# Rescheduling of the weight-chunk splitting around SiLU, product and activation split in the mixture-of-experts loop, on the scalar, vector and tensor engines

A Trainium2 kernel in raw Bass, reviewed for correctness before it was run.

## The reference

~~~python
import jax, jax.numpy as jnp
from jax import lax
import numpy as np
D_MODEL = 1024
BATCH = 1
SEQ = 256
DEPTH = 2
MEM_LEN = 256
BLK = 128
ROPE_THETA = 10000.0
EPS = 1e-6
NEG_INF = -1e30
A_HEADS = 8
A_KV_HEADS = 2
A_HEAD_DIM = 64
A_WINDOW = 128
B_HEADS = 8
B_Q_RANK = 256
B_KV_RANK = 128
B_NOPE = 64
B_ROPE = 32
B_V = 64
M_HEADS = 4
M_HEAD_DIM = 128
D_FF = 3584
N_EXPERTS = 8
TOP_K = 2
N_BRANCHES = 3
BRANCH_WIDTH = 512
IN_SIZES = (A_HEADS * A_HEAD_DIM,
            A_KV_HEADS * A_HEAD_DIM,
            A_KV_HEADS * A_HEAD_DIM,
            B_Q_RANK,
            B_KV_RANK,
            B_ROPE,
            M_HEADS * M_HEAD_DIM,
            N_BRANCHES * D_MODEL)
IN_WIDTH = 512 + 128 + 128 + 256 + 128 + 32 + 512 + 3 * 1024
kernel_name = "hybrid_gated_swa_mla_mem_moe_encoder"
def rms_norm(x, g):
    xf = x.astype(jnp.float32)
    y = xf * lax.rsqrt(jnp.mean(xf * xf, axis=-1, keepdims=True) + EPS)
    return (y * g.astype(jnp.float32)).astype(x.dtype)
def rotary(x, pos):
    d = x.shape[-1]
    half = d // 2
    inv_freq = jnp.power(jnp.float32(ROPE_THETA), -jnp.arange(half, dtype=jnp.float32) * (2.0 / d))
    ang = pos.astype(jnp.float32)[:, :, None, None] * inv_freq
    cos, sin = jnp.cos(ang), jnp.sin(ang)
    xf = x.astype(jnp.float32)
    x1, x2 = xf[..., :half], xf[..., half:]
    return jnp.concatenate([x1 * cos - x2 * sin, x2 * cos + x1 * sin], axis=-1).astype(x.dtype)
def window_gqa(q, k, v, sink):
    b, s_len = q.shape[0], q.shape[1]
    nb = s_len // BLK
    grp = A_HEADS // A_KV_HEADS
    qb = q.reshape(b, nb, BLK, A_KV_HEADS, grp, A_HEAD_DIM)
    def band(t):
        tp = jnp.pad(t, ((0, 0), (BLK, BLK), (0, 0), (0, 0))).reshape(b, nb + 2, BLK, A_KV_HEADS, A_HEAD_DIM)
        return jnp.concatenate([tp[:, :-2], tp[:, 1:-1], tp[:, 2:]], axis=2)
    kw, vw = band(k), band(v)
    rel = jnp.arange(3 * BLK)[None, :] - BLK - jnp.arange(BLK)[:, None]
    k_abs = (jnp.arange(nb)[:, None] - 1) * BLK + jnp.arange(3 * BLK)[None, :]
    mask = (jnp.abs(rel) <= A_WINDOW)[None] & ((k_abs >= 0) & (k_abs < s_len))[:, None, :]
    sc = jnp.einsum('bnqkgd,bnjkd->bkgnqj', qb, kw, preferred_element_type=jnp.float32) * (A_HEAD_DIM ** -0.5)
    sc = jnp.where(mask, sc, NEG_INF)
    sk = sink.astype(jnp.float32).reshape(1, A_KV_HEADS, grp, 1, 1, 1)
    m = jnp.maximum(sc.max(axis=-1, keepdims=True), sk)
    e = jnp.exp(sc - m)
    p = e / (e.sum(axis=-1, keepdims=True) + jnp.exp(sk - m))
    o = jnp.einsum('bkgnqj,bnjkd->bnqkgd', p.astype(v.dtype), vw)
    return o.reshape(b, s_len, A_HEADS * A_HEAD_DIM)
def latent_attention(c_q, c_kv, k_rope_raw, pos, g_q, w_uq, g_kv, w_ukv):
    b, s_len = c_q.shape[0], c_q.shape[1]
    q = (rms_norm(c_q, g_q) @ w_uq).reshape(b, s_len, B_HEADS, B_NOPE + B_ROPE)
    q_nope, q_rope = q[..., :B_NOPE], rotary(q[..., B_NOPE:], pos)
    kv = (rms_norm(c_kv, g_kv) @ w_ukv).reshape(b, s_len, B_HEADS, B_NOPE + B_V)
    k_nope, v = kv[..., :B_NOPE], kv[..., B_NOPE:]
    k_rope = rotary(k_rope_raw[:, :, None, :], pos)[:, :, 0]
    scale = (B_NOPE + B_ROPE) ** -0.5
    nb = s_len // BLK
    def to_blocks(t):
        return jnp.moveaxis(t.reshape(b, nb, BLK, *t.shape[2:]), 1, 0)
    def attend(blk):
        qn, qr = blk
        sc = (jnp.einsum('bqhd,bkhd->bhqk', qn, k_nope, preferred_element_type=jnp.float32)
              + jnp.einsum('bqhd,bkd->bhqk', qr, k_rope, preferred_element_type=jnp.float32)) * scale
        p = jax.nn.softmax(sc, axis=-1)
        return jnp.einsum('bhqk,bkhd->bqhd', p.astype(v.dtype), v)
    o = lax.map(attend, (to_blocks(q_nope), to_blocks(q_rope)))
    return jnp.moveaxis(o, 0, 1).reshape(b, s_len, B_HEADS * B_V)
def memory_attention(q_flat, mem_n, w_kv):
    b, s_len = q_flat.shape[0], q_flat.shape[1]
    n_mem = mem_n.shape[1]
    kv = (mem_n @ w_kv).reshape(b, n_mem, 2, M_HEADS, M_HEAD_DIM)
    k, v = kv[:, :, 0], kv[:, :, 1]
    q = q_flat.reshape(b, s_len, M_HEADS, M_HEAD_DIM)
    sc = jnp.einsum('bqhd,bkhd->bhqk', q, k, preferred_element_type=jnp.float32) * (M_HEAD_DIM ** -0.5)
    p = jax.nn.softmax(sc, axis=-1)
    o = jnp.einsum('bhqk,bkhd->bqhd', p.astype(v.dtype), v)
    return o.reshape(b, s_len, M_HEADS * M_HEAD_DIM)
def swiglu(h, w_gate, w_up, w_down):
    return (jax.nn.silu(h @ w_gate) * (h @ w_up)) @ w_down
def moe_swiglu(h, w_router, w_gate, w_up, w_down):
    b, s_len, d = h.shape
    n_tok = b * s_len
    n_asg = n_tok * TOP_K
    ht = h.reshape(n_tok, d)
    logits = jnp.matmul(ht, w_router, preferred_element_type=jnp.float32)
    top_v, top_i = lax.top_k(logits, TOP_K)
    top_w = jax.nn.softmax(top_v, axis=-1)
    flat_e = top_i.reshape(n_asg)
    flat_tok = jnp.repeat(jnp.arange(n_tok, dtype=jnp.int32), TOP_K)
    flat_w = top_w.reshape(n_asg)
    order = jnp.argsort(flat_e)
    sorted_e = flat_e[order]
    counts = jnp.bincount(flat_e, length=N_EXPERTS)
    padded = (counts + BLK - 1) // BLK * BLK
    start = jnp.cumsum(counts) - counts
    pad_end = jnp.cumsum(padded)
    pad_start = pad_end - padded
    dest = pad_start[sorted_e] + jnp.arange(n_asg) - start[sorted_e]
    n_slots = n_asg + N_EXPERTS * BLK
    n_blk = n_slots // BLK
    tok_buf = jnp.full((n_slots,), n_tok, jnp.int32).at[dest].set(flat_tok[order])
    w_buf = jnp.zeros((n_slots,), jnp.float32).at[dest].set(flat_w[order])
    blk_e = jnp.minimum(jnp.searchsorted(pad_end, jnp.arange(n_blk) * BLK, side='right'), N_EXPERTS - 1)
    h_pad = jnp.concatenate([ht, jnp.zeros((1, d), ht.dtype)], axis=0)
    def expert_block(args):
        tok, wt, e = args
        xb = h_pad[tok]
        y = (jax.nn.silu(xb @ w_gate[e]) * (xb @ w_up[e])) @ w_down[e]
        return y * wt[:, None].astype(h.dtype)
    y = lax.map(expert_block, (tok_buf.reshape(n_blk, BLK), w_buf.reshape(n_blk, BLK), blk_e))
    out = jnp.zeros((n_tok + 1, d), h.dtype).at[tok_buf].add(y.reshape(n_slots, d))
    return out[:n_tok].reshape(b, s_len, d)
def setup_inputs(seed: int = 0) -> dict:
    key = jax.random.key(seed)
    ks = jax.random.split(key, 24)
    n_dense = (DEPTH + 1) // 2
    n_moe = DEPTH // 2
    def w(k, shape, fan_in):
        return jax.random.normal(k, shape, jnp.float32) * (fan_in ** -0.5)
    def gain(k, shape):
        return 1.0 + 0.02 * jax.random.normal(k, shape, jnp.float32)
    x = jax.random.normal(ks[0], (BATCH, SEQ, D_MODEL), jnp.float32)
    mem = jax.random.normal(ks[1], (BATCH, MEM_LEN, D_MODEL), jnp.float32)
    positions = (jax.random.randint(ks[2], (BATCH, 1), 0, SEQ, dtype=jnp.int32)
                 + jnp.arange(SEQ, dtype=jnp.int32)[None, :])
    return {
        "x": x,
        "mem": mem,
        "positions": positions,
        "g_mix": gain(ks[3], (DEPTH, D_MODEL)),
        "w_in": w(ks[4], (DEPTH, D_MODEL, IN_WIDTH), D_MODEL),
        "g_q_lat": gain(ks[5], (DEPTH, B_Q_RANK)),
        "w_uq": w(ks[6], (DEPTH, B_Q_RANK, B_HEADS * (B_NOPE + B_ROPE)), B_Q_RANK),
        "g_kv_lat": gain(ks[7], (DEPTH, B_KV_RANK)),
        "w_ukv": w(ks[8], (DEPTH, B_KV_RANK, B_HEADS * (B_NOPE + B_V)), B_KV_RANK),
        "sink": 0.5 * jax.random.normal(ks[9], (DEPTH, A_HEADS), jnp.float32),
        "w_mem_kv": w(ks[10], (DEPTH, D_MODEL, 2 * M_HEADS * M_HEAD_DIM), D_MODEL),
        "w_branch": w(ks[11], (DEPTH, N_BRANCHES, BRANCH_WIDTH, D_MODEL), BRANCH_WIDTH),
        "w_out": w(ks[12], (DEPTH, D_MODEL, D_MODEL), D_MODEL),
        "g_ffn": gain(ks[13], (DEPTH, D_MODEL)),
        "w_gate_dense": w(ks[14], (n_dense, D_MODEL, D_FF), D_MODEL),
        "w_up_dense": w(ks[15], (n_dense, D_MODEL, D_FF), D_MODEL),
        "w_down_dense": w(ks[16], (n_dense, D_FF, D_MODEL), D_FF),
        "w_router": w(ks[17], (n_moe, D_MODEL, N_EXPERTS), D_MODEL),
        "w_gate_exp": w(ks[18], (n_moe, N_EXPERTS, D_MODEL, D_FF), D_MODEL),
        "w_up_exp": w(ks[19], (n_moe, N_EXPERTS, D_MODEL, D_FF), D_MODEL),
        "w_down_exp": w(ks[20], (n_moe, N_EXPERTS, D_FF, D_MODEL), D_FF),
        "g_mem": gain(ks[21], (D_MODEL,)),
        "g_final": gain(ks[22], (D_MODEL,)),
    }
def reference(x, mem, positions, g_mix, w_in, g_q_lat, w_uq, g_kv_lat, w_ukv, sink, w_mem_kv,
              w_branch, w_out, g_ffn, w_gate_dense, w_up_dense, w_down_dense, w_router,
              w_gate_exp, w_up_exp, w_down_exp, g_mem, g_final):
    b, s_len, _ = x.shape
    mem_n = rms_norm(mem, g_mem)
    split_points = [int(p) for p in np.cumsum(IN_SIZES)[:-1]]
    for l in range(DEPTH):
        h = rms_norm(x, g_mix[l])
        qa, ka, va, cq, ckv, kr, qm, gates = jnp.split(h @ w_in[l], split_points, axis=-1)
        y_a = window_gqa(rotary(qa.reshape(b, s_len, A_HEADS, A_HEAD_DIM), positions),
                         rotary(ka.reshape(b, s_len, A_KV_HEADS, A_HEAD_DIM), positions),
                         va.reshape(b, s_len, A_KV_HEADS, A_HEAD_DIM), sink[l])
        y_b = latent_attention(cq, ckv, kr, positions, g_q_lat[l], w_uq[l], g_kv_lat[l], w_ukv[l])
        y_m = memory_attention(qm, mem_n, w_mem_kv[l])
        g = jax.nn.sigmoid(gates.astype(jnp.float32)).astype(x.dtype).reshape(b, s_len, N_BRANCHES, D_MODEL)
        mixed = (g[:, :, 0] * (y_a @ w_branch[l, 0])
                 + g[:, :, 1] * (y_b @ w_branch[l, 1])
                 + g[:, :, 2] * (y_m @ w_branch[l, 2]))
        x = x + mixed @ w_out[l]
        h = rms_norm(x, g_ffn[l])
        if l % 2 == 0:
            i = l // 2
            x = x + swiglu(h, w_gate_dense[i], w_up_dense[i], w_down_dense[i])
        else:
            i = l // 2
            x = x + moe_swiglu(h, w_router[i], w_gate_exp[i], w_up_exp[i], w_down_exp[i])
    return rms_norm(x, g_final)
_drawn_inputs = setup_inputs
def setup_inputs(seed=0):
    import zlib
    import numpy as np
    out = dict(_drawn_inputs(seed))
    spreads = {}
    factors = {'g_mix': 8.0,
     'g_q_lat': 8.0,
     'g_kv_lat': 3.746,
     'sink': 8.0,
     'g_mem': 8.0,
     'g_final': 7.991,
     'g_ffn': 3.373}
    for name, (base, spread) in spreads.items():
        noise = np.random.default_rng([zlib.crc32(name.encode()), seed]).standard_normal(out[name].shape)
        drawn = base * np.exp(spread * noise) if base else spread * noise
        out[name] = __import__('jax').numpy.asarray(drawn.astype(out[name].dtype))
    for name, factor in factors.items():
        out[name] = (out[name] * factor).astype(out[name].dtype)
    return out
~~~

## The kernel before

This version passed the check below.

Parts that the change does not touch are left out, as marked.

~~~python
from contextlib import ExitStack
import concourse.bass as bass
from concourse import mybir
F32 = mybir.dt.float32
F32R = mybir.dt.float32r
I32 = mybir.dt.int32
U32 = mybir.dt.uint32
ALU = mybir.AluOpType
ACT = mybir.ActivationFunctionType
AX = mybir.AxisListType
P = 128
TOK = 256
NT = TOK // P
D = 1024
KD = D // P
DEPTH = 2
A_HEADS, A_KV, A_DIM = 8, 2, 64
B_HEADS, B_NOPE, B_ROPE, B_V = 8, 64, 32, 64
B_QK = B_NOPE + B_ROPE
Q_RANK, KV_RANK = 256, 128
M_HEADS, M_DIM = 4, 128
D_FF = 3584
FF_GROUP = 512
GROUPS = D_FF // FF_GROUP
EXPERTS = 8
SLOTS = 128
BRANCHES = 3
EPS = 1e-6
MASKED = -1e30
THETA = 10000.0
COL_QA = 0
COL_KVCQ = A_HEADS * A_DIM
COL_CKVKR = COL_KVCQ + 2 * A_KV * A_DIM + Q_RANK
COL_QM = COL_CKVKR + KV_RANK + B_ROPE
COL_GATES = COL_QM + M_HEADS * M_DIM
CHUNK = 1024
RAW = 6
DEEP = 12
SPLIT = 4
FFN_CHUNKS = 3 * GROUPS * 4
PAIR_CHUNKS = 24
assert FFN_CHUNKS % DEEP == 0 and FFN_CHUNKS % SPLIT == 0
assert PAIR_CHUNKS % RAW == 0 and PAIR_CHUNKS % SPLIT == 0
TWO_PI_HI = 6.28125
TWO_PI_MID = 0.0019350051879882812
TWO_PI_LO = 3.01991598196e-07
ROUND = 12582912.0
PI_BELOW = 3.1415925
class Tally:
# ... lines 50 to 70 left out
    def last(self, name, key):
        base, per, times = self.events[name, key]
        return base + (times - 1) * per
    def before(self, name, key, it=0):
        return self.after(name, key, it) - 1
def mixer_chunks(l):
    return ([("qa", l, c) for c in range(4)] + [("kvcq", l, c) for c in range(4)]
# ... lines 78 to 81 left out
            + [("out", l, n, c) for part in range(2) for n in range(2) for c in (2 * part, 2 * part + 1)])
def group_order():
    steps = [("GU", 0)]
    for g in range(1, GROUPS):
        steps += [("GU", g), ("D", g - 1)]
    return steps + [("D", GROUPS - 1)]
def group_chunks(tag, kind, g):
    if kind == "GU":
        return [(tag, "G", g, c) for c in range(4)] + [(tag, "U", g, c) for c in range(4)]
    return [(tag, "D", g, c) for c in range(4)]
def build_tally():
    tl = Tally()
    areas, full_by, free_by, prior, latest = {}, {}, {}, {}, {}
    def psum(key, area, full=None, free=None):
# ... lines 96 to 99 left out
        if free is None:
            free = (f"psum_free{area}", key)
            tl.add(*free)
        full_by[key], free_by[key] = full, free
# ... lines 104 to 129 left out
    for l in range(DEPTH):
# ... lines 131 to 172 left out
        if l == 0:
            def dense_step(kind, g, tag):
                last_chunk = chunks(group_chunks(tag, kind, g))
                if kind == "GU":
                    for name in ("silu_done", "act_ready", "hi_copied", "act_split"):
                        tl.add(name, (tag, g))
                    psum((tag, "G", g), 0, ("chunk", (tag, "G", g, 3)), ("silu_done", (tag, g)))
                    psum((tag, "U", g), 1, last_chunk, ("act_ready", (tag, g)))
                return last_chunk
            dense_step("GU", 0, "dense")
            tl.enter_loop()
            for tag, kind, g in dense_pair():
# ... lines 185 to 190 left out
        else:
            psum(("router",), 2)
            tl.add("turns_ready", "turns")
            psum(("rank",), 3, free=("turns_ready", "turns"))
            psum(("zero",), 2)
            tl.add("routed", "first")
            split(("gather", "first"), 3)
            experts_from[0] = tl.count["chunk"]
            tl.enter_loop()
            tl.add("routed", "onehot_w")
            tl.add("routed", "onehot")
            for kind, g in group_order():
                last_chunk = chunks(group_chunks("moe", kind, g))
                if kind == "GU":
                    tl.add("silu_done", ("moe", g))
                    tl.add("act_ready", ("moe", g))
                    psum(("moe", "GU", g), 0, last_chunk, ("act_ready", ("moe", g)))
                    if g == 0:
                        for t in range(NT):
                            tl.add("x_added", ("scatter", t))
                            psum(("scatter", t), (3, 2)[t], free=("x_added", ("scatter", t)))
                        split(("moe", "T", 0), 1)
                    if g == 1:
                        psum(("T_back",), 1)
                elif g + 1 < GROUPS:
                    split(("moe", "T", g + 1), 1)
                    if g + 1 == GROUPS - 1:
                        split(("gather", "next"), 3)
            tl.leave_loop(EXPERTS)
    return tl, areas, full_by, free_by, prior, tiles
def dense_pair():
    return [("pair", "GU", 1), ("pair", "D", 0), ("pair", "GU", 2), ("pair", "D", 1)]
def attention_units():
    return [("A", j) for j in range(4)] + [("B", j) for j in range(4)] + [("M", j) for j in range(2)]
def y_place(u):
    kind, j = attention_units()[u]
    return {"A": (j, 1), "B": (4 + j, 1), "M": (8 + 2 * j, 2)}[kind]
def attention_steps():
    gates = [(g, c) for g in range(6) for c in range(4)]
    n = len(attention_units())
    steps = []
    for u in range(n + 2):
        step = []
        if u < n:
            step.append(("QK", u))
        if gates:
            step.append(("gate", gates.pop(0)))
        if u >= 2:
            step.append(("PV", u - 2))
        if 1 <= u <= n:
            step.append(("T", u - 1))
        if gates:
            step.append(("gate", gates.pop(0)))
        steps.append(step)
    assert not gates
    return steps
def trunk_kernel(nc, A, inv_freq, out):
    tl, areas, full_by, free_by, prior, tiles = build_tally()
    units = attention_units()
    with ExitStack() as ctx:
        def sem(name):
            return ctx.enter_context(nc.semaphore(name))
        def sb_in(scope):
            return lambda name, shape, dt=F32: scope.enter_context(nc.sbuf_tensor(name, shape, dt))
        sb = sb_in(ctx)
        raw = [sb(f"raw{i}", [P, CHUNK]) for i in range(RAW)]
        whi = [sb(f"whi{i}", [P, CHUNK], F32R) for i in range(SPLIT)]
        wlo = [sb(f"wlo{i}", [P, CHUNK], F32R) for i in range(SPLIT)]
        x = sb("x", [P, NT, D])
        gain = sb("gain", [P, D])
# ... lines 261 to 378 left out
        ps = [ctx.enter_context(nc.psum_tensor(f"ps{a}", [P, CHUNK], F32)) for a in range(4)]
# ... lines 380 to 384 left out
        psum_full = [sem(f"psum_full{a}") for a in range(4)]
        psum_free = [sem(f"psum_free{a}") for a in range(4)]
        hi_copied = sem("hi_copied")
        mem_loaded = sem("mem_loaded")
# ... lines 389 to 443 left out
        def wait_free_in_loop(eng, key, it):
            a = areas[key]
            eng.wait_ge(psum_free[a], tl.before(f"psum_free{a}", key, it))
        def wait_read(eng, key, it=0):
            name, event = free_by[key]
# ... lines 449 to 527 left out
        DENSE_TURNS = (GROUPS - 1) // 2
# ... lines 529 to 618 left out
        def _(eng):
            s = nc.scalar
            def hi_of(key, it=0):
# ... lines 622 to 625 left out
                if not isinstance(it, int) or n >= SPLIT:
                    eng.wait_ge(chunk_used, chunk_no(key, it) - SPLIT + 1)
                s.activation(whi[n % SPLIT][:, 0:w], raw[tile(key)][:, 0:w], ACT.Copy).then_inc(chunk_hi, 1)
            def copy_hi(key, dst, src, it=0):
                wait_full(eng, key, it)
                s.activation(dst, src, ACT.Copy).then_inc(hi_copied, 1)
            def copy_out(key, dst, src, it=0):
                wait_full(eng, key, it)
                a = areas[key]
                s.activation(dst, src, ACT.Copy).then_inc(psum_free[a], 1)
            def squares(src, added=None):
                for half in range(2):
# ... lines 638 to 673 left out
            for l in range(DEPTH):
                todo = mixer_chunks(l)
                done = [2 if l == 0 else 0]
                def ahead(key, more=3):
                    upto = min(len(todo), todo.index(key) + 1 + more)
                    for k in todo[done[0]:upto]:
                        hi_of(k)
                    done[0] = max(done[0], upto)
                ahead(("qa", l, 0))
                if l:
# ... lines 684 to 722 left out
                def exps(u):
                    kind, j = units[u]
                    eng.wait_ge(max_ready, l * len(units) + u + 1)
                    if kind == "A":
                        for q in range(4):
# ... lines 728 to 763 left out
                for g in range(6):
                    eng.wait_ge(psum_free[3], tl.after("psum_free3", ("gate", l, g)))
                    part = gates[:, 4 * g:4 * g + 4, :]
                    s.activation(part, part, ACT.Sigmoid).then_inc(gates_ready, 1)
# ... lines 768 to 780 left out
                if l == 0:
                    for key in dense_first[2:SPLIT]:
                        hi_of(key)
                transposed(("hT", 2 * l + 1))
                if l == 0:
                    def dense_silu(tag, g, it=0):
                        wait_full(eng, (tag, "G", g), it)
                        if tag == "pair":
                            eng.wait_ge(act_ready, tl.before("act_ready", (tag, g), it))
                        s.activation(silu[:, :, :], ps[0][:, :].rearrange("p (a n) -> p a n", a=4),
                                     ACT.Silu).then_inc(silu_done, 1)
                    def dense_hi(tag, g, pair, it=0):
                        eng.wait_ge(act_ready, tl.after("act_ready", (tag, g), it))
                        s.activation(actT_hi[pair][:, :, :], act[:, :, :], ACT.Copy).then_inc(hi_copied, 1)
                    for key in dense_first[SPLIT:7]:
                        hi_of(key)
                    dense_silu("dense", 0)
                    hi_of(dense_first[7])
                    dense_hi("dense", 0, 0)
                    with s.Fori(0, DENSE_TURNS) as it:
                        for tag, kind, g in dense_pair():
                            keys = group_chunks(tag, kind, g)
                            if kind == "GU":
                                for key in keys[0:7]:
                                    hi_of(key, it)
                                dense_silu(tag, g, it)
                                hi_of(keys[7], it)
                            else:
                                for key in keys[0:3]:
                                    hi_of(key, it)
                                dense_hi(tag, g + 1, (g + 1) % 2, it)
                                hi_of(keys[3], it)
                    for key in dense_last:
                        hi_of(key)
            eng.wait_ge(router_loaded, 16)
            s.activation(wr_hi[:, :, :], wr[:, :, :], ACT.Copy).then_inc(wr_hi_ready, 1)
            eng.wait_ge(diff_ready, 1)
            s.activation(pair_e[:, :], pair_d[:, :], ACT.Exp).then_inc(ratio_ready, 1)
            copy_hi(("gather", "first"), xg_hi[:, :, :].rearrange("p k n -> p (k n)"), ps[3][:, :])
            wait_full(eng, ("zero",))
            eng.wait_ge(turns_ready, 1)
            turns = s.value_load(turns_i[0:1, 0:1], min_val=EXPERTS, max_val=2 * EXPERTS)
            with s.Fori(0, turns) as e:
                todo_m = list(moe_loop)
                def more(n):
                    for key in todo_m[0:n]:
                        hi_of(key, e)
                    del todo_m[0:n]
                def moe_silu(g):
                    wait_full(eng, ("moe", "GU", g), e)
                    if g:
                        eng.wait_ge(act_ready, tl.after("act_ready", ("moe", g - 1), e))
                    s.activation(silu_m[:, :], ps[0][:, 0:FF_GROUP], ACT.Silu).then_inc(silu_done, 1)
                def moe_hi(g):
                    key = ("moe", "T", g)
                    wait_full(eng, key, e)
                    s.activation(actm_hi[g % 2][:, :, :], ps[1][:, 0:FF_GROUP].rearrange("p (a n) -> p a n", a=4),
                                 ACT.Copy).then_inc(hi_copied, 1)
                more(4)
                eng.wait_ge(chunk_used, chunk_no(moe_loop[0], e))
                s.activation(y_sb[:, :], ps[2][:, :], ACT.Copy).then_inc(y_copied, 1)
                more(6)
                moe_silu(0)
                moe_hi(0)
                for g in range(1, GROUPS):
                    more(8)
                    moe_silu(g)
                    more(4)
                    moe_hi(g)
                copy_hi(("gather", "next"), xg_hi[:, :, :].rearrange("p k n -> p (k n)"), ps[3][:, :], e)
                more(len(todo_m))
            eng.wait_ge(chunk_used, chunk_no(moe_loop[0], turns))
            s.activation(y_sb[:, :], ps[2][:, :], ACT.Copy).then_inc(y_copied, 1)
            for half in range(2):
                for t in range(NT):
                    eng.wait_ge(x_added, tl.after("x_added", ("scatter", t), turns))
                    cols = slice(512 * half, 512 * (half + 1))
                    s.activation(junk[:, t, cols], x[:, t, cols], ACT.Square,
                                 accum_out=sumsq[:, half, t:t + 1]).then_inc(sumsq_ready, 1)
        @block.vector
        def _(eng):
            v = nc.vector
            steps = [0]
            def step(ins):
                steps[0] += 1
                ins.then_inc(dve_step, 1)
                eng.wait_ge(dve_step, steps[0])
            def lo_of(key, it=0):
                n = slot(key)
                w = chunk_width(key)
                eng.wait_ge(chunk_hi, chunk_no(key, it) + 1)
                v.tensor_tensor(wlo[n % SPLIT][:, 0:w], raw[tile(key)][:, 0:w], whi[n % SPLIT][:, 0:w].bitcast(F32),
                                ALU.subtract).then_inc(chunk_split, 1)
            def rest(key, lo, src, hi, it=0):
                eng.wait_ge(hi_copied, tl.after("hi_copied", key, it))
                v.tensor_tensor(lo, src, hi.bitcast(F32), ALU.subtract).then_inc(psum_free[areas[key]], 1)
            def norm(n, src, dst):
                eng.wait_ge(sumsq_ready, 2 * NT * (n + 1))
                step(v.tensor_tensor(meansq[:, :], sumsq[:, 0, :], sumsq[:, 1, :], ALU.add))
                v.tensor_scalar(meansq[:, :], meansq[:, :], 1.0 / D, EPS, ALU.mult, ALU.add).then_inc(meansq_ready, 1)
                eng.wait_ge(rstd_ready, n + 1)
# ... lines 882 to 913 left out
            seq = opening + mixer_chunks(0)[0:2]
            for key in seq[0:SPLIT]:
                lo_of(key)
            seq = seq[SPLIT:]
            eng.wait_ge(small_loaded, 16 * (NT + 1 + 3 * DEPTH))
            step(v.tensor_copy(pos_f[:, :], pos_i[:, :]))
            for t in range(NT):
                step(v.tensor_scalar(ang[:, 2, t, :], freqs[:, :], pos_f[:, t:t + 1], None, ALU.mult))
            for out_i, quarter in ((0, 0.0), (1, 0.25)):
# ... lines 923 to 934 left out
                step(v.tensor_tensor(r, r, k, ALU.add))
                v.tensor_scalar(r, r, PI_BELOW, -PI_BELOW, ALU.min, ALU.max).then_inc(angles_ready, 1)
            for l in range(DEPTH):
                for key in seq[0:5]:
# ... lines 939 to 945 left out
                wait_full(eng, key)
                v.tensor_copy(vM[:, l, :, :].rearrange("p t n -> p (t n)"), area(key)[:, :]).then_inc(psum_free[3], 1)
                for key in seq[0:2]:
                    lo_of(key)
# ... lines 950 to 956 left out
            for l in range(DEPTH):
                todo = mixer_chunks(l)
                done = [2 if l == 0 else 0]
                def ahead(key, more=3):
                    upto = min(len(todo), todo.index(key) + 1 + more)
                    for k in todo[done[0]:upto]:
                        lo_of(k)
                    done[0] = max(done[0], upto)
                ahead(("qa", l, 0))
                if l:
# ... lines 967 to 1017 left out
                wait_full(eng, key)
                v.tensor_copy(vB[:, :, :].rearrange("p t n -> p (t n)"), area(key)[:, :]).then_inc(psum_free[3], 1)
                key = ("T_qb", l, 1)
                wait_full(eng, key)
                v.tensor_copy(qBT[:, 4:8, :].rearrange("p h n -> p (h n)"), area(key)[0:B_QK, :]).then_inc(psum_free[1], 1)
                def maxima(u):
                    kind, j = units[u]
                    key = ("S", l, u)
                    wait_full(eng, key)
                    if kind == "A":
                        if u >= 2:
                            wait_full(eng, ("pT", l, u - 2))
                        v.scalar_tensor_tensor(probs[:, u % 2, :, :, :].rearrange("p h t n -> p h (t n)"),
                                               area(key)[:, :].rearrange("p (h n) -> p h n", h=2), A_DIM ** -0.5,
                                               mask[:, :, :].rearrange("p t n -> p (t n)").unsqueeze(1).to_broadcast([P, 2, NT * TOK]),
                                               ALU.mult, ALU.add).then_inc(psum_free[0], 1)
                        wait_read(eng, key)
                        step(v.tensor_reduce(row_max[:, :], probs[:, u % 2, :, :, :].rearrange("p h t n -> p (h t) n"),
                                             AX.X, ALU.max))
                        both = sink[:, l, 2 * j:2 * j + 2].unsqueeze(2).to_broadcast([P, 2, NT])
                        m22 = row_max[:, :].rearrange("p (h t) -> p h t", h=2)
                        step(v.tensor_tensor(m22, m22, both, ALU.max))
                        step(v.tensor_scalar(neg_max[:, :], row_max[:, :], -1.0, None, ALU.mult))
                        v.tensor_tensor(sink_arg[:, :].rearrange("p (h t) -> p h t", h=2),
                                        neg_max[:, :].rearrange("p (h t) -> p h t", h=2), both,
                                        ALU.add).then_inc(max_ready, 1)
                    else:
                        scale = (B_QK if kind == "B" else M_DIM) ** -0.5
                        step(v.tensor_reduce(row_max[:, :], area(key)[:, :].rearrange("p (q n) -> p q n", q=4),
                                             AX.X, ALU.max))
                        v.tensor_scalar(neg_max[:, :], row_max[:, :], -scale, None, ALU.mult).then_inc(max_ready, 1)
                def normalise(u):
# ... lines 1050 to 1057 left out
                for n_step, st in enumerate(attention_steps()):
                    if 1 <= n_step <= len(units):
                        normalise(n_step - 1)
                    for kind, n in st:
# ... lines 1062 to 1070 left out
                for h in range(2):
                    for i in range(BRANCHES):
# ... lines 1073 to 1080 left out
                        v.tensor_tensor(dst[:, :, :], area(key)[:, :].rearrange("p (a n) -> p a n", a=4),
                                        gates[:, 4 * g:4 * g + 4, :], ALU.mult).then_inc(psum_free[areas[key]], 1)
                        wait_read(eng, key)
                        if i == 1:
# ... lines 1085 to 1103 left out
                if l == 0:
                    for key in dense_first[2:SPLIT]:
                        lo_of(key)
                transposed(("hT", 2 * l + 1))
                if l == 0:
# ... lines 1109 to 1113 left out
                    def act_rest(tag, g, pair, it=0):
                        eng.wait_ge(hi_copied, tl.after("hi_copied", (tag, g), it))
                        v.tensor_tensor(actT_lo[pair][:, :, :], act[:, :, :], actT_hi[pair][:, :, :].bitcast(F32),
                                        ALU.subtract).then_inc(act_split, 1)
                    for key in dense_first[SPLIT:]:
                        lo_of(key)
                    product("dense", 0)
                    act_rest("dense", 0, 0)
                    with v.Fori(0, DENSE_TURNS) as it:
                        for tag, kind, g in dense_pair():
                            keys = group_chunks(tag, kind, g)
                            if kind == "GU":
                                for key in keys:
                                    lo_of(key, it)
                            else:
                                for key in keys[0:3]:
                                    lo_of(key, it)
                                eng.wait_ge(act_split, tl.before("act_split", (tag, g + 1), it))
                                product(tag, g + 1, it)
                                act_rest(tag, g + 1, (g + 1) % 2, it)
# ... lines 1134 to 1142 left out
            eng.wait_ge(routing_constants, 7)
            v.tensor_copy(logits[:, :, :], ps[2][:, :].rearrange("p (t n) -> p t n", t=NT)[:, :, 0:EXPERTS]).then_inc(psum_free[2], 1)
            wait_read(eng, ("router",))
            for t in range(NT):
                step(v.max(top8[:, t, :], logits[:, t, :]))
                step(v.max_index(top_i[:, t, :], top8[:, t, :], logits[:, t, :]))
            step(v.tensor_copy(top_f[:, :, :], top_i[:, :, :]))
# ... lines 1150 to 1163 left out
            for t in range(NT):
                step(v.tensor_scalar(logits[:, t, :], ps[3][:, EXPERTS * t:EXPERTS * (t + 1)], 1.0, None, ALU.add))
                step(v.tensor_tensor(logits[:, t, :], logits[:, t, :], routed[:, t, :], ALU.mult))
                for turn in range(2):
                    part = route[:, EXPERTS * turn:EXPERTS * (turn + 1), :]
                    step(v.tensor_scalar(part[:, :, t], logits[:, t, :], float(1 + SLOTS * turn), None, ALU.subtract))
                    step(v.tensor_copy(part[:, :, 2 + t], route_w[:, t, :]))
            step(v.tensor_reduce(most[:, :], ps[3][:, NT * EXPERTS:(NT + 1) * EXPERTS], AX.X, ALU.max))
            step(v.tensor_scalar(turns_f[:, :], most[:, :], SLOTS + 0.5, float(EXPERTS), ALU.is_gt, ALU.mult))
            step(v.tensor_scalar(turns_f[:, :], turns_f[:, :], float(EXPERTS), None, ALU.add))
            v.tensor_copy(turns_i[:, :], turns_f[:, :]).then_inc(turns_ready, 1)
            eng.wait_ge(turns_ready, 1)
            turns = v.value_load(turns_i[0:1, 0:1], min_val=EXPERTS, max_val=2 * EXPERTS)
            def slots_of(e, tile_, name, dst, weights):
                v.tensor_copy(tile_[:, :], route[:, bass.ds(e, 1), :].rearrange("p a b -> p (a b)")).then_inc(picked, 1)
                eng.wait_ge(picked, name)
                for t in range(NT):
                    if weights:
                        ins = v.tensor_scalar(dst[:, t, :], iotaS[:, :], tile_[:, t:t + 1], tile_[:, 2 + t:3 + t],
                                              ALU.is_equal, ALU.mult)
                    else:
                        ins = v.tensor_scalar(dst[:, t, :], iotaS[:, :], tile_[:, t:t + 1], None, ALU.is_equal)
                ins.then_inc(routed_sem, 1)
            step(v.tensor_copy(cur_next[:, :], route[:, 0, :]))
            for t in range(NT):
                ins = v.tensor_scalar(onehot[:, t, :], iotaS[:, :], cur_next[:, t:t + 1], None, ALU.is_equal)
            ins.then_inc(routed_sem, 1)
            rest(("gather", "first"), xg_lo[:, :, :].rearrange("p k n -> p (k n)"), ps[3][:, :],
                 xg_hi[:, :, :].rearrange("p k n -> p (k n)"))
            def add_scattered(e):
                for t in range(NT):
                    key = ("scatter", t)
                    wait_full(eng, key, e)
                    v.tensor_tensor(x[:, t, :], area(key)[:, :], x[:, t, :], ALU.add).then_inc(x_added, 1)
            with v.Fori(0, turns) as e:
                todo_m = list(moe_loop)
                def more(n):
                    for key in todo_m[0:n]:
                        lo_of(key, e)
                    del todo_m[0:n]
                def moe_product(g):
                    eng.wait_ge(silu_done, tl.after("silu_done", ("moe", g), e))
                    if g:
                        wait_full(eng, ("moe", "T", g - 1), e)
                    v.tensor_tensor(act_m[:, :], ps[0][:, FF_GROUP:], silu_m[:, :], ALU.mult).then_inc(act_ready, 1)
                def moe_rest(g):
                    rest(("moe", "T", g), actm_lo[g % 2][:, :, :],
                         ps[1][:, 0:FF_GROUP].rearrange("p (a n) -> p a n", a=4), actm_hi[g % 2][:, :, :], e)
                more(10)
                moe_product(0)
                add_scattered(e)
                moe_rest(0)
                slots_of(e, cur, e * 2 + 1, onehot_w, True)
                slots_of(e + 1, cur_next, e * 2 + 2, onehot, False)
                for g in range(1, GROUPS):
                    more(8)
                    moe_product(g)
                    if g == 1:
                        wait_full(eng, ("T_back",), e)
                        v.tensor_copy(back[:, :], ps[1][:, 0:TOK]).then_inc(psum_free[1], 1)
                    more(4)
                    moe_rest(g)
                rest(("gather", "next"), xg_lo[:, :, :].rearrange("p k n -> p (k n)"), ps[3][:, :],
                     xg_hi[:, :, :].rearrange("p k n -> p (k n)"), e)
                more(len(todo_m))
            add_scattered(turns)
            norm(5, x, normed)
        @block.tensor
        def _(pe):
            mm = nc.tensor.matmul
            def three(o, w_hi, w_lo, a_hi, a_lo, start, stop, stationary):
                for i, (w, a) in enumerate(((w_hi, a_hi), (w_hi, a_lo), (w_lo, a_hi))):
                    lhsT, rhs = (w, a) if stationary else (a, w)
                    ins = mm(o, lhsT, rhs, start=start and i == 0, stop=stop and i == 2, skip_group_check=True)
                return ins
            def wait_chunk(key, it=0):
                pe.wait_ge(chunk_split, chunk_no(key, it) + 1)
                n = slot(key) % SPLIT
                return whi[n], wlo[n]
            def stationary_chunk(key, a_hi, a_lo, out, first, last, it=0):
                hi, lo = wait_chunk(key, it)
                for kk in range(2):
                    for j in range(4):
                        w = slice(512 * kk + P * j, 512 * kk + P * (j + 1))
                        ins = three(out[:, TOK * j:TOK * (j + 1)], hi[:, w], lo[:, w], a_hi(kk), a_lo(kk),
                                    first and kk == 0 and j % 2 == 0, last and kk == 1, True)
                return ins
            def moving_chunk(key, a_hi, a_lo, outs, blocks, width, first, last, it=0):
                hi, lo = wait_chunk(key, it)
                for kk in range(blocks):
                    w = slice(width * kk, width * (kk + 1))
                    for t, o in enumerate(outs):
                        ins = three(o, hi[:, w], lo[:, w], a_hi(kk, t), a_lo(kk, t),
                                    first and kk == 0, last and kk == blocks - 1, False)
                return ins
# ... lines 1259 to 1281 left out
            def stationary_section(keys, full_key, act_of, name=None):
                wait_free(pe, full_key)
                for i, key in enumerate(keys):
                    if name is not None:
                        wait_piece(name, i)
                    used(stationary_chunk(key, *act_of(i), area(full_key), i == 0, i == len(keys) - 1))
            def moving_section(keys, full_key, width, blocks, act_of, name=None):
                wait_free(pe, full_key)
                for i, key in enumerate(keys):
                    if name is not None:
                        wait_piece(name, i)
                    used(moving_chunk(key, *act_of(i), banks(full_key, width), blocks, width, i == 0, i == len(keys) - 1))
            pe.wait_ge(constants, 6)
            transposes(("memT",), 0)
# ... lines 1296 to 1298 left out
            for l in range(DEPTH):
# ... lines 1300 to 1390 left out
                def turn(u):
                    key = ("pT", l, u)
                    pe.wait_ge(probs_ready, l * len(units) + u + 1)
                    wait_free(pe, key)
                    for h in range(2):
# ... lines 1396 to 1430 left out
                for h in range(2):
                    for i in range(BRANCHES):
                        wait_read(pe, ("oT", l, len(units) - 1))
                        stationary_section([("branch", l, h, i, c) for c in range(2)], ("branch", l, h, i),
                                           lambda c: (lambda kk: y_hi[:, 4 * i + 2 * c + kk, :],
# ... lines 1436 to 1446 left out
                if l == 0:
# ... lines 1448 to 1453 left out
                    def up(tag, g, it=0):
                        for which, a, freed, name in (("G", 0, silu_done, "silu_done"), ("U", 1, act_ready, "act_ready")):
                            if tag == "dense":
                                wait_free(pe, (tag, which, g))
                            else:
                                pe.wait_ge(freed, tl.before(name, (tag, g), it))
                            for c in range(4):
                                if tag == "dense":
# ... lines 1462 to 1475 left out
                    with nc.tensor.Fori(0, DENSE_TURNS) as it:
                        for tag, kind, g in dense_pair():
                            if kind == "GU":
                                up(tag, g, it)
                            else:
# ... lines 1481 to 1500 left out
            ins.then_inc(psum_full[2], 1)
            def gather():
                for k in range(KD):
                    for t in range(NT):
# ... lines 1505 to 1515 left out
            pe.wait_ge(routed_sem, 1)
            gather()
            turns = nc.tensor.value_load(turns_i[0:1, 0:1], min_val=EXPERTS, max_val=2 * EXPERTS)
            with nc.tensor.Fori(0, turns) as e:
                pe.wait_ge(psum_free[3], tl.before("psum_free3", ("gather", "next"), e))
                def transposed_act(g):
                    key = ("moe", "T", g)
# ... lines 1523 to 1526 left out
                    ins.then_inc(psum_full[1], 1)
                for kind, g in group_order():
                    if kind == "GU":
                        if g:
                            pe.wait_ge(act_ready, tl.after("act_ready", ("moe", g - 1), e))
                        for which in "GU":
                            o = ps[0][:, 0:FF_GROUP] if which == "G" else ps[0][:, FF_GROUP:]
                            for c in range(4):
                                ins = moving_chunk(("moe", which, g, c), lambda kk, t: xg_hi[:, 2 * c + kk, :],
                                                   lambda kk, t: xg_lo[:, 2 * c + kk, :], [o], 2, 512, c == 0, c == 3, e)
                                used(ins)
                        if g == 0:
                            scatter(e)
                            transposed_act(0)
                        if g == 1:
                            pe.wait_ge(routed_sem, tl.after("routed", "onehot_w", e))
                            wait_free_in_loop(pe, ("T_back",), e)
                            for t in range(NT):
                                ins = nc.tensor.transpose(ps[1][:, P * t:P * (t + 1)], onehot_w[:, t, :], ident[:, :])
                            ins.then_inc(psum_full[1], 1)
                    else:
                        wait_read(pe, ("moe", "T", g), e)
                        if g == 0:
                            pe.wait_ge(x_added, tl.after("x_added", ("scatter", 1), e))
                        for j in range(4):
                            hi, lo = wait_chunk(("moe", "D", g, j), e)
                            for half in range(2):
                                w = slice(512 * half, 512 * (half + 1))
                                ins = three(ps[2][:, w], hi[:, w], lo[:, w], actm_hi[g % 2][:, j, :],
                                            actm_lo[g % 2][:, j, :], g == 0 and j == 0, g == GROUPS - 1 and j == 3, False)
                            used(ins)
                        if g + 1 < GROUPS:
                            transposed_act(g + 1)
                        if g + 2 == GROUPS:
                            pe.wait_ge(routed_sem, tl.after("routed", "onehot", e))
                            gather()
            scatter(turns)
INPUTS = ["x", "mem", "positions", "g_mix", "w_in", "g_q_lat", "w_uq", "g_kv_lat", "w_ukv", "sink", "w_mem_kv",
          "w_branch", "w_out", "g_ffn", "w_gate_dense", "w_up_dense", "w_down_dense", "w_router", "w_gate_exp",
          "w_up_exp", "w_down_exp", "g_mem", "g_final"]
def kernel(**inputs):
    import numpy as np
    import concourse.bacc as bacc
    from concourse.bass_utils import run_bass_kernel_spmd
    nc = bacc.Bacc("TRN2", target_bir_lowering=False, num_devices=1)
    arrays, args = {}, {}
    freqs = []
    for dim in (A_DIM, B_ROPE):
        exponent = -np.arange(dim // 2, dtype=np.float32) * np.float32(2.0 / dim)
        freqs.append(np.power(np.float64(THETA), exponent.astype(np.float64)).astype(np.float32))
    arrays["inv_freq"] = np.concatenate(freqs)
    for name in INPUTS:
        arrays["in_" + name] = np.ascontiguousarray(inputs[name])
    for name, a in arrays.items():
        args[name] = nc.dram_tensor(name, a.shape, mybir.dt.from_np(a.dtype), kind="ExternalInput").ap()
    out = nc.dram_tensor("out", (1, TOK, D), F32, kind="ExternalOutput").ap()
    trunk_kernel(nc, {n: args["in_" + n] for n in INPUTS}, args["inv_freq"], out)
    r = run_bass_kernel_spmd(nc, [arrays], core_ids=[0])
    return r.results[0]["out"]
~~~

## The change

The change makes the scalar and vector engines split expert weight chunks as far ahead as the four-slot `whi`/`wlo` ring allows before each blocking step (SiLU, gated product, activation split). This should keep the tensor engine supplied while those steps run. The relative counts of `more(n)` become absolute positions `upto(n)`, computed by `before_silu` and `before_split` from the order in which the tensor engine consumes chunks. All 84 chunks of an expert are now split before the next expert's gathered tokens are evacuated, so the final scatter gets an explicit wait on `psum_free[3]`.

~~~diff
--- before.py
+++ after.py
@@ -219,8 +219,15 @@
             tl.leave_loop(EXPERTS)
     return tl, areas, full_by, free_by, prior, tiles
 def dense_pair():
     return [("pair", "GU", 1), ("pair", "D", 0), ("pair", "GU", 2), ("pair", "D", 1)]
+def before_silu(g):
+    return order_index("GU", g) + 8 + SPLIT - 1
+def before_split(g):
+    return order_index("GU", 0) + 8 + SPLIT if g == 0 else order_index("D", g - 1) + 4 + SPLIT - 1
+def order_index(kind, g):
+    steps = group_order()
+    return sum(8 if k == "GU" else 4 for k, _ in steps[:steps.index((kind, g))])
 def attention_units():
     return [("A", j) for j in range(4)] + [("B", j) for j in range(4)] + [("M", j) for j in range(2)]
 def y_place(u):
     kind, j = attention_units()[u]
@@ -820,13 +827,13 @@
             wait_full(eng, ("zero",))
             eng.wait_ge(turns_ready, 1)
             turns = s.value_load(turns_i[0:1, 0:1], min_val=EXPERTS, max_val=2 * EXPERTS)
             with s.Fori(0, turns) as e:
-                todo_m = list(moe_loop)
-                def more(n):
-                    for key in todo_m[0:n]:
+                done_m = [0]
+                def upto(n):
+                    for key in moe_loop[done_m[0]:n]:
                         hi_of(key, e)
-                    del todo_m[0:n]
+                    done_m[0] = max(done_m[0], n)
                 def moe_silu(g):
                     wait_full(eng, ("moe", "GU", g), e)
                     if g:
                         eng.wait_ge(act_ready, tl.after("act_ready", ("moe", g - 1), e))
@@ -835,21 +842,22 @@
                     key = ("moe", "T", g)
                     wait_full(eng, key, e)
                     s.activation(actm_hi[g % 2][:, :, :], ps[1][:, 0:FF_GROUP].rearrange("p (a n) -> p a n", a=4),
                                  ACT.Copy).then_inc(hi_copied, 1)
-                more(4)
+                upto(4)
                 eng.wait_ge(chunk_used, chunk_no(moe_loop[0], e))
                 s.activation(y_sb[:, :], ps[2][:, :], ACT.Copy).then_inc(y_copied, 1)
-                more(6)
+                upto(before_silu(0))
                 moe_silu(0)
+                upto(before_split(0))
                 moe_hi(0)
                 for g in range(1, GROUPS):
-                    more(8)
+                    upto(before_silu(g))
                     moe_silu(g)
-                    more(4)
+                    upto(before_split(g))
                     moe_hi(g)
+                upto(FFN_CHUNKS)
                 copy_hi(("gather", "next"), xg_hi[:, :, :].rearrange("p k n -> p (k n)"), ps[3][:, :], e)
-                more(len(todo_m))
             eng.wait_ge(chunk_used, chunk_no(moe_loop[0], turns))
             s.activation(y_sb[:, :], ps[2][:, :], ACT.Copy).then_inc(y_copied, 1)
             for half in range(2):
                 for t in range(NT):
@@ -1195,38 +1203,41 @@
                     key = ("scatter", t)
                     wait_full(eng, key, e)
                     v.tensor_tensor(x[:, t, :], area(key)[:, :], x[:, t, :], ALU.add).then_inc(x_added, 1)
             with v.Fori(0, turns) as e:
-                todo_m = list(moe_loop)
-                def more(n):
-                    for key in todo_m[0:n]:
+                done_m = [0]
+                def upto(n):
+                    for key in moe_loop[done_m[0]:n]:
                         lo_of(key, e)
-                    del todo_m[0:n]
+                    done_m[0] = max(done_m[0], n)
                 def moe_product(g):
                     eng.wait_ge(silu_done, tl.after("silu_done", ("moe", g), e))
                     if g:
                         wait_full(eng, ("moe", "T", g - 1), e)
                     v.tensor_tensor(act_m[:, :], ps[0][:, FF_GROUP:], silu_m[:, :], ALU.mult).then_inc(act_ready, 1)
                 def moe_rest(g):
                     rest(("moe", "T", g), actm_lo[g % 2][:, :, :],
                          ps[1][:, 0:FF_GROUP].rearrange("p (a n) -> p a n", a=4), actm_hi[g % 2][:, :, :], e)
-                more(10)
+                upto(before_silu(0))
                 moe_product(0)
+                upto(before_split(0))
                 add_scattered(e)
                 moe_rest(0)
+                upto(before_split(0) + 2)
                 slots_of(e, cur, e * 2 + 1, onehot_w, True)
+                upto(before_split(0) + 4)
                 slots_of(e + 1, cur_next, e * 2 + 2, onehot, False)
                 for g in range(1, GROUPS):
-                    more(8)
+                    upto(before_silu(g))
                     moe_product(g)
                     if g == 1:
                         wait_full(eng, ("T_back",), e)
                         v.tensor_copy(back[:, :], ps[1][:, 0:TOK]).then_inc(psum_free[1], 1)
-                    more(4)
+                    upto(before_split(g))
                     moe_rest(g)
+                upto(FFN_CHUNKS)
                 rest(("gather", "next"), xg_lo[:, :, :].rearrange("p k n -> p (k n)"), ps[3][:, :],
                      xg_hi[:, :, :].rearrange("p k n -> p (k n)"), e)
-                more(len(todo_m))
             add_scattered(turns)
             norm(5, x, normed)
         @block.tensor
         def _(pe):
@@ -1559,8 +1570,9 @@
                             transposed_act(g + 1)
                         if g + 2 == GROUPS:
                             pe.wait_ge(routed_sem, tl.after("routed", "onehot", e))
                             gather()
+            pe.wait_ge(psum_free[3], tl.before("psum_free3", ("gather", "next"), turns))
             scatter(turns)
 INPUTS = ["x", "mem", "positions", "g_mix", "w_in", "g_q_lat", "w_uq", "g_kv_lat", "w_ukv", "sink", "w_mem_kv",
           "w_branch", "w_out", "g_ffn", "w_gate_dense", "w_up_dense", "w_down_dense", "w_router", "w_gate_exp",
           "w_up_exp", "w_down_exp", "g_mem", "g_final"]
~~~

## The check

The check is the build for the chip, then a run in the instruction-level simulator with its race detector on. The run must end, and the outputs must be finite and agree with the reference within bounds. The ways it can end:

A. it passes
B. a data race: two accesses to the same memory (SBUF, PSUM or DRAM) that nothing orders, a PSUM bank conflict among them
C. a semaphore race: a wait that different increments can meet, or an increment or clear that is not ordered with a wait and can change what the wait sees
D. deadlock or hang: instructions wait on each other for ever, whether the build finds the cycle, the simulator stops, or the run times out
E. NaN or inf turns up in an output or on the way
F. wrong values: finite, but they differ from the reference by more than the check allows
G. a read of memory that was never written or still holds another tile's data, or an access out of bounds
H. the build refuses the kernel: no space, an operand or instruction that the hardware rules do not allow, or a check of the builder such as low-precision accumulation
I. the chip stops the program with an error

## The review, before the run

**Chunk positions.** `group_order` puts GU0 at 0, GU1 at 8, D0 at 16, GU2 at 20, D1 at 28, up to GU6 at 68, D5 at 76 and D6 at 80. `before_silu` gives 11, 19, 31, 43, 55, 67, 79. `before_split` gives 12, 23, 35, 47, 59, 71, 83. The sequence never decreases, and `upto(FFN_CHUNKS)` ends at 84. Each chunk is split once and in order on both engines, so `chunk_hi` and `chunk_split` still match `chunk_no`. `done_m` restarts at 0 inside the traced loop body. The local `upto` inside `ahead` is a separate scope.

**Deadlock over the four-slot ring.** `hi_of` for chunk n waits until chunk n-4 is used.
- Before SiLU g the furthest chunk is GU(g)+10, which needs GU(g)+6. That lies inside the group whose PSUM the SiLU awaits anyway.
- For g >= 1, the furthest chunk before split g is D(g-1)+6, which needs D(g-1)+2. The tensor engine reaches it after `wait_read(pe, ("moe", "T", g), e)` for group g-1. The vector engine's `moe_rest(g-1)` comes earlier in its stream.
- For g = 0, chunk 11 needs chunk 7, the end of GU0.
- Chunks 12 to 15 need 8 to 11. The tensor engine uses those after `act_ready` of group 0, which `moe_product(0)` has already posted.
- The `T_back` transpose follows chunk 15 and needs `onehot_w`. The vector engine builds it after chunk 13 and before splitting 14 and 15, so nothing circles.
- D0 also needs `x_added`, and `add_scattered(e)` precedes it.
- At the tail, chunk 82 needs 78 and chunk 83 needs 79. `T6` needs only `moe_product(6)` and D5.
- D6 does not depend on evacuating the next gather, so scalar chunks 0–3 of the next trip can proceed.

**Area 3 and `xg`: the place deserving least trust.** Formerly two chunks, 82 and 83, were split after the gather evacuation. The last D6 chunks therefore ordered `scatter(turns)` behind it. That ordering is gone, because `rest(("gather", "next"), ...)` is now last. Inside the loop, the top-of-trip wait with `tl.before(..., e)` still guards GU0's reads of `xg_hi`/`xg_lo` and the scatter into `ps[3]`.

After the loop the new wait uses `tl.before(..., turns)`. In the loop only the gather's `rest` adds to `psum_free[3]`, since scatter 0 is freed through `x_added`. If K counts everything up to the first gather, the wait is K + turns, exactly the final count. It is reachable, and it covers the scalar copy too, because `rest` waits on `hi_copied`.

**Other event orders.** `hi_copied` stays T0..T6, then gather. `psum_free[1]` stays T0, `T_back`, T1..T6. `picked` and `routed_sem` keep their order.

**Buffer reuse.**
- `wlo` is safe through used, then hi, then lo.
- `actm_*[g % 2]` is safe because T(g) follows D(g-1), hence D(g-2).
- `act_m` and `silu_m` are covered by the T wait and `act_ready`. Across trips, the T6 evacuation covers them.
- `onehot` is rewritten only after the previous gather was evacuated.
- `xg_*` is rewritten after the gather, which follows GU6 in tensor-engine order.
- `y_sb` is rewritten only after all the previous expert's chunks are used.
- Raw tiles are still released by `chunk_split`, after both readers.

**PSUM banks.** As the Trainium skill's "PSUM — Partial Sum Buffer" states, two engines on one bank and quadrant at once is an error. In `ps[0]`, the next GU waits for `act_ready`, which implies SiLU is done. For the activation transposes in `ps[1]` and the gather in `ps[3]`, the vector read waits for the scalar copy and the next tensor write waits for `psum_free`; scatter 0 in `ps[3]` is freed through `x_added`. In `ps[2]`, `y_copied` and `x_added` separate the users; the scalar copy's position is unchanged.

**Build and numerics.** No shape, dtype or allocation changes. `turns` already appears in the same tally expressions, such as `chunk_no(moe_loop[0], turns)`. Arithmetic and accumulation order are the same, so values should equal the earlier version's.

The remaining doubt lies in omitted lines such as `scatter` and `transposed_act`, whose unchanged waits might have relied on the old interleaving.

A 92%, B 3%, C 1%, D 2%, E 0.3%, F 0.7%, G 0.3%, H 0.5%, I 0.2%.

Forecast: A.

## The result

The version passed the check.

## An earlier try

An earlier version of this change failed with a data race:

~~~text
PsumBankConflict: PSUM bank conflict (core 0): PE WRITE(ps3) and the earlier DVE READ(ps3) both use PSUM bank 6, partitions 0-31, and nothing orders them: the earlier instruction is DVE instruction #1472 and engine PE is only synchronized with DVE instructions through #1471. Two engines may not access one 2048-byte PSUM bank within the same 32-partition quadrant at the same time, reads included and whether or not their bytes overlap (here partitions 0-127 on DVE and 0-127 on PE): the bank is one single-ported RAM per partition and the hardware does not arbitrate. On trn2 the NEFF runs to completion and NRT reports TRAINIUM_NC_ERROR_TYPE_PSUM_COLLISION (NRT_EXEC_COMPLETED_WITH_ERR, code 1004), a colliding read can return corrupted data and a colliding Activation or DVE write is mostly dropped; measured for every pairing of a PE write, an Activation read or write and a DVE read or write in one block, clean across quadrants and across banks. Order the two with a semaphore wait, or put them on different banks. (neuron-cc's scheduler fences such pairs, in a pass concourse does not run; Tile serializes the accesses to each PSUM bank.)
[cut]
~~~

From that version to this one:

~~~diff
--- before.py
+++ after.py
@@ -1565,18 +1565,19 @@
                                 w = slice(512 * half, 512 * (half + 1))
                                 ins = three(ps[2][:, w], hi[:, w], lo[:, w], actm_hi[g % 2][:, j, :],
                                             actm_lo[g % 2][:, j, :], g == 0 and j == 0, g == GROUPS - 1 and j == 3, False)
                             used(ins)
                         if g + 1 < GROUPS:
                             transposed_act(g + 1)
                         if g + 2 == GROUPS:
                             pe.wait_ge(routed_sem, tl.after("routed", "onehot", e))
                             gather()
+            pe.wait_ge(psum_free[3], tl.before("psum_free3", ("gather", "next"), turns))
             scatter(turns)
 INPUTS = ["x", "mem", "positions", "g_mix", "w_in", "g_q_lat", "w_uq", "g_kv_lat", "w_ukv", "sink", "w_mem_kv",
           "w_branch", "w_out", "g_ffn", "w_gate_dense", "w_up_dense", "w_down_dense", "w_router", "w_gate_exp",
           "w_up_exp", "w_down_exp", "g_mem", "g_final"]
 def kernel(**inputs):
     import numpy as np
     import concourse.bacc as bacc
     from concourse.bass_utils import run_bass_kernel_spmd
     nc = bacc.Bacc("TRN2", target_bir_lowering=False, num_devices=1)
~~~

## Why

The version passed, and the earlier try settles which line carries it. The printed difference between the two is one statement before the final scatter.

**`ps[3]` after the loop.** `rest(("gather", "next"), ...)` on the vector engine reads `ps[3]`. `scatter(turns)` on the tensor engine then writes area 3 for `t = 0`, by `(3, 2)[t]`.

In the version before, `more(10)` plus six rounds of `more(8)` and `more(4)` split 82 of 84 chunks before that `rest`. Chunks 82 and 83 were split after it. The last down-projection waits for them through `wait_chunk`, so the tensor engine reached the final scatter behind the read. Nothing said so explicitly.

With `upto(FFN_CHUNKS)` ahead of `rest`, the last `chunk_split` increment proves that the vector engine has finished that split and says nothing about the `rest` after it. The earlier try had no wait that ordered the read before the scatter, and it failed: "PE WRITE(ps3) and the earlier DVE READ(ps3) both use PSUM bank 6". The tool says PE was synchronized "only" through DVE instruction #1471, while the read is #1472. That fits a last split followed at once by `rest`. The instruction numbers alone do not name the lines; the one-line repair does.

**The repaired count.** Within each trip, the visible increment of `psum_free[3]` is the one in the gather's `rest`; scatter 0 is freed through `x_added`. With K as the count through the first gather, `tl.before("psum_free3", ("gather", "next"), turns)` is K + turns, the final count. `rest` waits on `hi_copied` first, so the scalar engine's read of `ps[3]` is covered too. A wait one lower would again admit the scatter before the last read. One higher would never be met. Neither was run.

**`ps[3]` and `xg_*` between trips.** The top-of-trip wait `tl.before("psum_free3", ("gather", "next"), e)` was already there. It holds the next GU0 reads and scatter behind the evacuation. Adding only the after-loop wait cleared the check, which agrees.

**The four-slot ring.** `hi_of` waits for chunk n-4 to be used.
- `before_silu(0)` is 11, so the furthest chunk is 10 and needs chunk 6, inside GU0. By this count a limit of 12 would still work (not run). At 13, the scalar engine would wait ahead of `moe_silu(0)` for chunk 8. The tensor engine holds chunk 8 behind `act_ready` of group 0, which needs that SiLU: a deadlock (not run).
- For g of 1 and more, the limit before the split reaches D(g-1)+6 and needs D(g-1)+2, which does not need `moe_hi(g)`.
- On the vector engine `onehot_w` is built after chunk 13. The tensor engine's printed wait for it comes after chunk 15, for `T_back`.

**Totals.** In each trip both engines walk `moe_loop` once, in order, to 84, so `chunk_hi` and `chunk_split` keep their meaning. No arithmetic or accumulation order changed in the printed lines.

**Not settled.** Nothing shows how much time the new order saves, or where the ring limits would first hang. `scatter`, `transposed_act` and `split` are left out in whole or in part, so what they hold rests on the pass.

## On a chip

The simulator pass gives no hardware timing, and no chip run is shown. By the conflict message and the Trainium skill's "PSUM — Partial Sum Buffer", the race of the earlier try would on trn2, where the two accesses meet, run to its end with status 1004 and possibly corrupted data; the printed code now orders that pair.

## The review in hindsight

The forecast was right, and the deciding step was the section on area 3 and `xg`. It counted that "two chunks, 82 and 83, were split after the gather evacuation", said that the last D6 chunks had therefore ordered `scatter(turns)` behind it, and noted "That ordering is gone". The earlier try failed at exactly this place.

It then worked the new wait out as K + turns, showed that count to be reachable, and noted that `hi_copied` extends it to the scalar engine's read. Its chunk numbers and ring dependencies hold up when recounted, and its separate in-loop argument agrees with the one-line repair. There is no real flaw to name. The doubt it kept concerned lines that are left out.

## What to carry to other kernels

When work is moved earlier on one engine, list what used to be ahead of it in that engine's order and now follows it, because a semaphore increment on a later compute instruction of an in-order engine may be all that orders the compute instructions ahead of it. DMAs issued from that engine are not covered by this, since they need not complete in issue order. Here, moving the last two chunk splits before a PSUM evacuation removed the only order between that read and a later write of the same bank. Check the code after a loop separately: a wait at the top of each trip does not cover the first access after the last trip. Give such an access its own wait, and count its value with the trip total put in.
